# A change to a kernel

A Trainium2 kernel in raw Bass. Each change is traced through the code before it is run; then its result is given, and at the end why.

## The inputs

From the reference program:

~~~python
D_MODEL = 1024
BATCH = 1
SEQ = 512
DEPTH = 2
CHUNK = 64
D_FF = 2816
D_CONV = 512
CONV_WIDTH = 31
GLA_HEADS = 4
GLA_DK = 64
GLA_DV = 128
D_GLA = GLA_HEADS * GLA_DV
D_MIX = D_CONV + D_GLA
GATE_RANK = 16
GATE_TAU = 16.0
N_MOD = 9
EPS = 1e-6
SPLITS = (D_CONV, 2 * D_CONV, 2 * D_CONV + GLA_HEADS * GLA_DK, 2 * D_CONV + 2 * GLA_HEADS * GLA_DK, 2 * D_CONV + 2 * GLA_HEADS * GLA_DK + D_GLA, 2 * D_CONV + 2 * GLA_HEADS * GLA_DK + 2 * D_GLA)
D_IN = SPLITS[-1] + GATE_RANK
kernel_name = 'hybrid_conformer_gla_macaron'
_drawn_inputs = setup_inputs
def setup_inputs(seed: int = 0) -> dict:
    key = jax.random.key(seed)
    ks = jax.random.split(key, 26)
    L = DEPTH
    def nrm(k, shape, scale):
        return jax.random.normal(k, shape, jnp.float32) * scale
    return {
        'x': nrm(ks[0], (BATCH, SEQ, D_MODEL), 1.0),
        'c': nrm(ks[1], (BATCH, D_MODEL), 1.0),
        'w_ada': nrm(ks[2], (L, D_MODEL, N_MOD * D_MODEL), 0.5 * D_MODEL ** -0.5),
        'b_ada': nrm(ks[3], (L, N_MOD * D_MODEL), 0.02),
        'g_norm_ffn1': 1.0 + nrm(ks[4], (L, D_MODEL), 0.02),
        'w_ffn1_in': nrm(ks[5], (L, D_MODEL, 2 * D_FF), D_MODEL ** -0.5),
        'w_ffn1_out': nrm(ks[6], (L, D_FF, D_MODEL), D_FF ** -0.5),
        'g_norm_mix': 1.0 + nrm(ks[7], (L, D_MODEL), 0.02),
        'w_in': nrm(ks[8], (L, D_MODEL, D_IN), D_MODEL ** -0.5),
        'w_dw': nrm(ks[9], (L, CONV_WIDTH, D_CONV), CONV_WIDTH ** -0.5),
        'b_dw': nrm(ks[10], (L, D_CONV), 0.02),
        'g_conv_ln': 1.0 + nrm(ks[11], (L, D_CONV), 0.02),
        'b_conv_ln': nrm(ks[12], (L, D_CONV), 0.02),
        'w_gate_up': nrm(ks[13], (L, GATE_RANK, GLA_HEADS * GLA_DK), GATE_RANK ** -0.5),
        'b_gate': nrm(ks[14], (L, GLA_HEADS * GLA_DK), 0.02),
        'g_gla_norm': 1.0 + nrm(ks[15], (L, GLA_HEADS, GLA_DV), 0.02),
        'w_out': nrm(ks[16], (L, D_MIX, D_MODEL), D_MIX ** -0.5),
        'g_norm_ffn2': 1.0 + nrm(ks[17], (L, D_MODEL), 0.02),
        'w_ffn2_in': nrm(ks[18], (L, D_MODEL, 2 * D_FF), D_MODEL ** -0.5),
        'w_ffn2_out': nrm(ks[19], (L, D_FF, D_MODEL), D_FF ** -0.5),
        'g_norm_final': 1.0 + nrm(ks[20], (D_MODEL,), 0.02),
        'w_ada_final': nrm(ks[21], (D_MODEL, 2 * D_MODEL), 0.5 * D_MODEL ** -0.5),
        'b_ada_final': nrm(ks[22], (2 * D_MODEL,), 0.02),
    }
def setup_inputs(seed=0):
    import zlib
    import numpy as np
    out = dict(_drawn_inputs(seed))
    spreads = {}
    factors = {'g_norm_ffn1': 8.0,
     'g_norm_mix': 6.582,
     'b_dw': 53.677,
     'g_conv_ln': 64.0,
     'b_conv_ln': 64.0,
     'b_gate': 8.0,
     'g_gla_norm': 8.0,
     'g_norm_ffn2': 8.0,
     'g_norm_final': 9.134,
     'b_ada_final': 2.767}
    for name, (base, spread) in spreads.items():
        noise = np.random.default_rng([zlib.crc32(name.encode()), seed]).standard_normal(out[name].shape)
        drawn = base * np.exp(spread * noise) if base else spread * noise
        out[name] = jnp.asarray(drawn.astype(out[name].dtype))
    for name, factor in factors.items():
        out[name] = (out[name] * factor).astype(out[name].dtype)
    return out
~~~

## The kernel

This version passes the check below. Parts that the changes do not touch are left out, as marked.

~~~python
from contextlib import ExitStack
import concourse.bass as bass
from concourse import mybir
F32 = mybir.dt.float32
F32R = mybir.dt.float32r
U32 = mybir.dt.uint32
ALU = mybir.AluOpType
ACT = mybir.ActivationFunctionType
P = 128
LAYERS = 2
D = 1024
T = 512
# ... lines 13 to 16 left out
EPS = 1e-6
HEADS = 4
CHUNK = 64
# ... lines 20 to 25 stand in the diff
D_IN = 2576
KU, CU = 4, 256
AHEAD = 4
# ... lines 29 to 48 left out
def trunk(nc, xT, cT, w_ada, b_adaT, g_normT, w_ffn1_in, w_ffn1_out, w_in, w_glr, w_ffn2_in, w_ffn2_out, w_out,
# ... lines 50 to 55 left out
    with ExitStack() as ctx:
        def sem(name):
            return ctx.enter_context(nc.semaphore(name))
# ... lines 59 to 68 left out
        h_hi = place("h_hi", [P, DK, T], F32R)
        h_lo = place("h_lo", [P, DK, T], F32R)
# ... lines 71 to 75 left out
        tmp = place("tmp", [P, 3, T])
        ssq = place("ssq", [P, T])
        inv = place("inv", [P, TB])
        ones = place("ones", [P, P])
        eps = place("eps", [P, 1])
        ident = place("ident", [P, P])
        mask_f = place("mask_f", [P, P])
        mask_b = place("mask_b", [P, P])
# ... lines 84 to 96 left out
        PAD = TAPS - 1
        glu = place("glu", [P, CK, PAD + T], F32, mix_map)
        conv = place("conv", [P, CK, T], F32, mix_map)
        bc = place("bc", [P, 2, T], F32, mix_map)
        k_bwd = place("k_bwd", [P, 2, T], F32, mix_map)
        k_fwd = place("k_fwd", [P, 2, T], F32, mix_map)
        k_end = place("k_end", [P, 2, T], F32, mix_map)
        q_fwd = place("q_fwd", [P, 2, T], F32, mix_map)
# ... lines 105 to 108 left out
        prod = place("prod", [P, 3, T], F32, [mix_map[0]])
        state = place("state", [P, 2, NCHUNK - 1, P], F32, mix_map)
        r_act = place("r_act", [P, HEADS, T], F32, mix_map)
# ... lines 112 to 122 left out
        b_dw, g_ln, b_ln, b_gate, g_gla = (cols[:, a:b] for a, b in ((0, 4), (4, 8), (8, 12), (12, 14), (14, 18)))
        bank = [ctx.enter_context(nc.psum_tensor(f"bank{i}", [P, T], F32)) for i in range(8)]
        IN_GATE, IN_UP, OUT_A, OUT_B = (0, 1), (2, 3), (4, 5), (6, 7)
        ADA_BANK_IN, ADA_BANK_OUT, STAT, SPREAD = 6, 2, 1, 7
# ... lines 127 to 157 left out
        gate_ready = sem("gate_ready")
        final_ready = sem("final_ready")
        stored = sem("stored")
# ... lines 161 to 168 stand in the diff
        glr_done = sem("glr_done")
        glr_out = sem("glr_out")
        z_done = sem("z_done")
# ... lines 172 to 178 left out
        r_out = sem("r_out")
        att_mm = sem("att_mm")
        att_sel = sem("att_sel")
# ... lines 182 to 184 left out
        st = sem("st")
        o_mm = sem("o_mm")
        o_sq = sem("o_sq")
        o_gated = sem("o_gated")
# ... lines 189 to 193 left out
        o_norm = sem("o_norm")
        y_round = sem("y_round")
        y_ready = sem("y_ready")
        mean_mm = sem("mean_mm")
        centred = sem("centred")
        c_sq = sem("c_sq")
        var_mm = sem("var_mm")
        ln_root = sem("ln_root")
        ln_inv = sem("ln_inv")
# ... lines 203 to 208 stand in the diff
            return (q_bwd if h < 2 else k_fwd)[:, h % 2, :]
        block = ctx.enter_context(nc.Block())
        @block.sync
        def _(sp):
            sp.dma_start(c_act[:], cT).then_inc(par_loaded, 16)
            sp.dma_start(b_ada[:], b_adaT).then_inc(par_loaded, 16)
            sp.dma_start(g_norm[:], g_normT).then_inc(par_loaded, 16)
# ... lines 216 to 255 left out
        def _(pool):
# ... lines 257 to 269 left out
            pool.affine_select(out=mask_f[:], in_=mask_f[:], compare_op=ALU.is_ge, fill=0.0, base=0,
                               pattern=[[1, P]], channel_multiplier=-1).then_inc(const_ready, 1)
            pool.affine_select(out=mask_b[:], in_=mask_b[:], compare_op=ALU.is_ge, fill=0.0, base=-1,
                               pattern=[[-1, P]], channel_multiplier=1).then_inc(const_ready, 1)
            pool.wait_ge(const_ready, 8)
            pool.memset(mask_f[0:CHUNK, CHUNK:P], 0.0).then_inc(const_ready, 1)
            pool.memset(mask_b[CHUNK:P, 0:CHUNK], 0.0).then_inc(const_ready, 1)
            pool.memset(mask_b[0:CHUNK, CHUNK:P], 0.0).then_inc(const_ready, 1)
            with pool.Fori(0, LAYERS) as l:
# ... lines 279 to 286 left out
                pool.dma_start(up_w[:], w_gate_up[:, bass.ds(l, 1), :].rearrange("r l c -> r (l c)")).then_inc(mixp_loaded, 16)
                pool.memset(glu[:, :, 0:PAD], 0.0).then_inc(built, 1)
                pool.memset(att[:], 0.0).then_inc(built, 1)
# ... lines 290 to 302 stand in the diff
        def _(pe):
            def three(out, a_hi, a_lo, b_hi, b_lo, first, last):
                nc.tensor.matmul(out, a_hi, b_hi, start=first, stop=False)
                nc.tensor.matmul(out, a_hi, b_lo, start=False, stop=False)
                return nc.tensor.matmul(out, a_lo, b_hi, start=False, stop=last)
            def unit(u, slot, banks, rhs_hi, rhs_lo, k0, total):
                pe.wait_ge(w_split, u + 1 + AHEAD)
                for k in range(KU):
                    for m in range(2):
                        mm = three(bank[banks[m]][:], w_hi[:, slot, k, m * P:(m + 1) * P], w_lo[:, slot, k, m * P:(m + 1) * P],
                                   rhs_hi[:, k0 + k, :], rhs_lo[:, k0 + k, :], k0 + k == 0, k0 + k == total - 1)
                mm.then_inc(w_used, 1)
            def unit_as_ready(u, slot, banks, rhs_hi, rhs_lo, k0, total, rounded, split, at, tiles=KU,
                              ends_pair=False):
                pe.wait_ge(w_split, u + 1 + AHEAD)
                for k in range(tiles):
                    first, last = k0 + k == 0, k0 + k == total - 1
                    w = [(w_hi[:, slot, k, m * P:(m + 1) * P], w_lo[:, slot, k, m * P:(m + 1) * P]) for m in range(2)]
                    pe.wait_ge(rounded, at + k + 1)
                    for m in range(2):
                        nc.tensor.matmul(bank[banks[m]][:], w[m][0], rhs_hi[:, k0 + k, :], start=first, stop=False)
                        nc.tensor.matmul(bank[banks[m]][:], w[m][1], rhs_hi[:, k0 + k, :], start=False, stop=False)
                    pe.wait_ge(split, at + k + 1)
                    for m in range(2):
                        mm = nc.tensor.matmul(bank[banks[m]][:], w[m][0], rhs_lo[:, k0 + k, :], start=False, stop=last)
# ... lines 328 to 330 left out
            def unit_by_tile(u, slot, banks, rhs_hi, rhs_lo, k0, tiles=KU):
                pe.wait_ge(w_split, u + 1 + AHEAD)
                for m in range(2):
                    for k in range(tiles):
                        mm = three(bank[banks[m]][:], w_hi[:, slot, k, m * P:(m + 1) * P], w_lo[:, slot, k, m * P:(m + 1) * P],
# ... lines 336 to 339 left out
            def ada_flush(blk, into):
                pe.wait_ge(ada_mac, (blk - ADA_PRE + 1) * DK + ADA_SLOTS)
                pe.wait_ge(mod_ready, blk)
                for n in range(DK):
                    mm = nc.tensor.matmul(bank[into][:, n:n + 1], ada_acc[:, n * P:(n + 1) * P], ones[:, 0:1],
                                          start=True, stop=True)
                mm.then_inc(ada_sum, 1)
            def column_sums(into, col, src, first, last):
                for b in range(TB):
                    mm = nc.tensor.matmul(bank[into][:, col + b:col + b + 1], src[:, b * P:(b + 1) * P], ones[:, 0:1],
                                          start=first and b == 0, stop=last, skip_group_check=True)
                return mm
# ... lines 352 to 397 left out
            def mixer(l):
# ... lines 399 to 408 left out
                for k in range(DK):
                    mm = three(bank[0][0:RANK, :], glr_hi[:, k, :], glr_lo[:, k, :], h_hi[:, k, :], h_lo[:, k, :],
# ... lines 411 to 415 left out
                for t in range(2):
                    mm = nc.tensor.matmul(bank[t][:], up_w[:, t * P:(t + 1) * P], glr[:], start=True, stop=True)
# ... lines 418 to 423 left out
                for half in range(2):
                    for c in range(2):
                        pe.wait_ge(w_split, base + 12 + 2 * half + c + 1 + AHEAD)
                        slot = 2 * half + c
                        for tb in range(TB):
                            for k in range(KU):
                                kk = c * KU + k
                                mm = three(bank[vbank[tb]][:, half * CU:(half + 1) * CU],
                                           h_hi[:, kk, tb * P:(tb + 1) * P], h_lo[:, kk, tb * P:(tb + 1) * P],
                                           w_hi[:, slot, k, :], w_lo[:, slot, k, :], kk == 0, kk == DK - 1)
                        mm.then_inc(w_used, 1)
                pe.wait_ge(qk_done, l * 10 + 10)
                for t in range(2):
                    for b in range(TB):
                        mm = nc.tensor.transpose(bank[4 + t][:, b * P:(b + 1) * P], k_end[:, t, b * P:(b + 1) * P], ident[:])
                    mm.then_inc(kT_mm, 1)
                for c in range(2):
                    unit(base + 16 + c, c, (2, 3), h_hi, h_lo, c * KU, DK)
                def scores(h):
                    t, s = h // 2, h % 2
                    rows = slice(CHUNK * s, CHUNK * s + CHUNK)
                    fwd, bwd = (6, 7) if s == 0 else (0, 1)
                    for kk, qq, into in ((k_fwd, q_fwd, fwd), (k_bwd, q_bwd, bwd)):
                        for b in range(TB):
                            mm = nc.tensor.matmul(bank[into][:, b * P:(b + 1) * P], kk[rows, t, b * P:(b + 1) * P],
                                                  qq[rows, t, b * P:(b + 1) * P], start=True, stop=True)
                    mm.then_inc(att_mm, 1)
                pe.wait_ge(v_out, l * TB + TB)
                scores(0)
# ... lines 453 to 482 stand in the diff
                            for b in range(TB - odd):
                                rows = slice(CHUNK * odd, CHUNK * odd + CHUNK)
                                mm = nc.tensor.matmul(
                                    bank[6 - 2 * t + odd][CHUNK * s:CHUNK * s + CHUNK, b * P:(b + 1) * P],
# ... lines 487 to 504 stand in the diff
                pe.wait_ge(o_gated, l * HEADS + 1)
                for h in range(HEADS):
                    pe.wait_ge(o_sq, l * HEADS + h + 1)
                    mm = column_sums(0, h * TB, o_square(h), h == 0, h == HEADS - 1)
                mm.then_inc(oss_mm, 1)
                pe.wait_ge(w_split, out + 1 + 1 + AHEAD)
                def conv_half(k):
                    for m in range(2):
                        mm = three(bank[6 + m][:], w_hi[:, 1, k, m * P:(m + 1) * P], w_lo[:, 1, k, m * P:(m + 1) * P],
                                   h_hi[:, k, :], h_lo[:, k, :], k == 0, False)
                    return mm
                conv_half(0)
                conv_half(1)
                for h in range(HEADS):
                    pe.wait_ge(o_diag, l * HEADS + h + 1)
                    nc.tensor.matmul(bank[h][:], ones[:], att[:, h, :], start=True, stop=True).then_inc(o_spread, 1)
                conv_half(2)
                conv_half(3).then_inc(w_used, 1)
                unit_as_ready(out + 2, 2, (4, 5), h_hi, h_lo, KU, DK, y_round, y_ready, l * DK + CK,
                              ends_pair=True)
                unit_by_tile(out + 3, 3, (6, 7), h_hi, h_lo, KU)
                unit(out + 4, 0, (0, 1), h_hi, h_lo, 0, DK)
                unit_by_tile(out + 5, 1, (0, 1), h_hi, h_lo, KU)
# ... lines 528 to 530 left out
            for b in range(ADA_PRE):
# ... lines 532 to 534 left out
                for n in range(DK):
                    mm = nc.tensor.matmul(bank[ADA_BANK_IN][:, n:n + 1], ada_acc[:, n * P:(n + 1) * P], ones[:, 0:1],
# ... lines 537 to 544 left out
        def _(act):
# ... lines 546 to 565 left out
            def ffn(l, f):
# ... lines 567 to 570 left out
                def in_block(b, first):
# ... lines 572 to 581 left out
                    for i in range(2):
                        act.wait_ge(g_ready, done + 2 * b + i + 1)
                        nc.scalar.activation(g_hi[:, bass.ds(2 * b + i, 1), :].rearrange("p k t -> p (k t)"), tmp[:, i, :],
                                             ACT.Copy).then_inc(g_round, 1)
# ... lines 586 to 592 left out
                        def step(m):
                            q = i * OUT_UNITS + m + AHEAD
                            tiles = FK % KU if q % OUT_UNITS == OUT_UNITS - 1 else KU
                            split(grp + BLOCKS + j * (2 * OUT_UNITS // AHEAD), q, tiles)
# ... lines 597 to 601 left out
            def mixer(l):
                n = l * 3 + 1
                grp = l * (LAYER_UNITS // AHEAD) + MIX_BASE // AHEAD
# ... lines 605 to 620 stand in the diff
                step(1)
                act.wait_ge(mixp_loaded, l * 64 + 64)
                nc.scalar.activation(glr_hi[:], glr_raw[:], ACT.Copy).then_inc(glrw_round, 1)
# ... lines 624 to 626 left out
                for i in range(2):
                    nc.scalar.activation(tmp[:, i, :], bank[2 + i][:], ACT.Sigmoid).then_inc(sig_done, 1)
                step(4)
                act.wait_ge(built, l * BUILDS + BUILDS)
                act.wait_ge(glu_done, l * CK + 2)
                products(1, 0, 4)
                for u in range(5, 8):
                    step(u)
                    if u < 7:
                        products(1, 4 * (u - 4), 4 * (u - 3))
                for i in range(2):
                    nc.scalar.activation(tmp[:, i, :], bank[6 + i][:], ACT.Sigmoid).then_inc(sig_done, 1)
                products(1, 12, 16)
                act.wait_ge(glr_done, l + 1)
                nc.scalar.activation(glr[:], bank[0][0:RANK, :], ACT.Copy).then_inc(glr_out, 1)
                products(1, 16, 18)
# ... lines 643 to 648 left out
                for t in range(2):
                    act.wait_ge(soft, l * 8 + 1 + t)
                    nc.scalar.activation(k_bwd[:, t, :], k_fwd[:, t, :], ACT.Abs).then_inc(soft, 1)
                for t in range(2):
                    act.wait_ge(soft, l * 8 + 3 + t)
                    nc.scalar.activation(k_bwd[:, t, :], k_bwd[:, t, :], ACT.Exp, scale=-1.0).then_inc(soft, 1)
                for t in range(2):
                    act.wait_ge(soft, l * 8 + 5 + t)
                    nc.scalar.activation(k_bwd[:, t, :], k_bwd[:, t, :], ACT.Ln, bias=1.0).then_inc(soft, 1)
                products(1, 21, 25)
                step(10)
                for t in range(2):
                    act.wait_ge(diff, l * 2 + t + 1)
                    ends = bc[:, t, :].rearrange("p (c j) -> p c j", j=CHUNK)[:, :, CHUNK - 1:CHUNK]
                    nc.scalar.activation(k_bwd[:, t, :], bc[:, t, :], ACT.Exp, scale=1.0 / TAU).then_inc(exps, 1)
                    nc.scalar.activation(k_fwd[:, t, :], bc[:, t, :], ACT.Exp, scale=-1.0 / TAU).then_inc(exps, 1)
                    nc.scalar.activation(k_end[:, t, :], k_end[:, t, :], ACT.Exp, scale=1.0 / TAU).then_inc(exps, 1)
                    nc.scalar.activation(end_exp[:, t, :], ends, ACT.Exp, scale=1.0 / TAU).then_inc(exps, 1)
                products(1, 25, 28)
                step(11)
                products(1, 28, 31)
# ... lines 670 to 698 stand in the diff
                                         scale=g_ln[:, i:i + 1]).then_inc(c_act_done, 1)
# ... lines 700 to 708 stand in the diff
                step(20)
                for h in range(HEADS):
                    act.wait_ge(o_norm, l * HEADS + h + 1)
                    nc.scalar.activation(h_hi[:, CK + h, :], v[:, h, :], ACT.Copy).then_inc(y_round, 1)
                step(21)
                for p_, steps in enumerate(((22,), (23,), (24, 25), (26, 27))):
                    for u in steps[:-1]:
                        step(u)
                    for t in range(2):
                        square(2 * p_ + t, t, DK + l * 3 * DK + DK, (n + 1) * DK)
# ... lines 719 to 721 left out
            nc.scalar.activation(c_act[:], c_act[:], ACT.Silu).then_inc(c_ready, 1)
            act.wait_ge(x_loaded, 16)
            act.wait_ge(w_split, AHEAD)
            for k in range(DK):
                if k >= 1:
                    act.wait_ge(ssq_ready, k)
                nc.scalar.activation(tmp[:, k % 2, :], x[:, k, :], ACT.Square).then_inc(sq_ready, 1)
# ... lines 729 to 740 left out
        def _(dve):
# ... lines 742 to 760 left out
            def on_diagonals(out, column):
                return nc.vector.tensor_tensor(out.rearrange("p (b i) -> p b i", i=P),
                                               ident[:].rearrange("p (o i) -> p o i", o=1).to_broadcast([P, TB, P]),
                                               column.rearrange("p (b o) -> p b o", o=1).to_broadcast([P, TB, P]), ALU.mult)
            def inv_rms(n, scale_at, mods):
                dve.wait_ge(mod_ready, mods)
                nc.vector.scalar_tensor_tensor(gain[:], mod[:, scale_at, :], 1.0,
                                               g_norm[:, bass.ds(n, 1), :].rearrange("p a k -> p (a k)"), ALU.add,
                                               ALU.mult).then_inc(gain_ready, 1)
                dve.wait_ge(rms_root, n + 1)
                nc.vector.reciprocal(inv[:], inv[:]).then_inc(rms_step, 1)
                dve.wait_ge(rms_step, 2 * n + 1)
                on_diagonals(ssq[:], inv[:]).then_inc(rms_step, 1)
                dve.wait_ge(gain_ready, n + 1)
                dve.wait_ge(spread, n + 1)
            def scale_x(n, k):
                nc.vector.scalar_tensor_tensor(tmp[:, k % 3, :], x[:, k, :], gain[:, k:k + 1], bank[SPREAD][:], ALU.mult,
                                               ALU.mult).then_inc(xn_ready, 1)
            def norm(n, shift, scale_at, mods):
                inv_rms(n, scale_at, mods)
                for k in range(DK + 1):
# ... lines 782 to 785 left out
                    if k >= 1:
                        dve.wait_ge(h_round, n * DK + k)
                        nc.vector.scalar_tensor_tensor(h_lo[:, k - 1, :], tmp[:, (k - 1) % 3, :], mod[:, shift, k - 1:k],
                                                       h_hi[:, k - 1, :].bitcast(F32), ALU.add, ALU.subtract).then_inc(h_ready, 1)
            def add_squares(slot, at):
# ... lines 791 to 799 stand in the diff
            def ffn(l, f):
                n = l * 3 + 2 * f
                grp = l * (LAYER_UNITS // AHEAD) + FFN_BASE[f] // AHEAD
                done = (l * 2 + f) * FK
                norm(n, 6 * f, 6 * f + 1, l * N_MOD + ADA_PRE + f * (ADA_IN + ADA_OUT))
                def in_block(b, blk, k0):
# ... lines 806 to 811 left out
                    for i in range(2):
                        dve.wait_ge(silu_done, done + 2 * b + i + 1)
                        nc.vector.tensor_tensor(tmp[:, i, :], tmp[:, i, :], bank[IN_UP[i]][:], ALU.mult).then_inc(g_ready, 1)
                    for i in range(2):
                        m = bass.ds(2 * b + i, 1)
                        dve.wait_ge(g_round, done + 2 * b + i + 1)
                        nc.vector.tensor_tensor(g_lo[:, m, :].rearrange("p k t -> p (k t)"), tmp[:, i, :],
# ... lines 819 to 825 left out
                    if f == 0:
                        finish_ada(blk, ADA_BANK_IN, j + ADA_PRE)
# ... lines 828 to 834 stand in the diff
                        def step(m):
                            q = i * OUT_UNITS + m + AHEAD
                            tiles = FK % KU if q % OUT_UNITS == OUT_UNITS - 1 else KU
                            split(grp + BLOCKS + j * (2 * OUT_UNITS // AHEAD), q, tiles)
# ... lines 839 to 842 left out
                        dve.wait_ge(gate_ready, l * 8 + 5 * f + 3)
# ... lines 844 to 853 left out
            def mixer(l):
                n = l * 3 + 1
                grp = l * (LAYER_UNITS // AHEAD) + MIX_BASE // AHEAD
                def step(u):
                    split(grp, u + AHEAD)
                def conv_taps(tile, first, last):
                    for j in range(first, last):
                        win, w = glu[:, tile, j:j + T], w_dw[:, tile, j:j + 1]
# ... lines 862 to 870 stand in the diff
                dve.wait_ge(glrw_round, l + 1)
                nc.vector.tensor_tensor(glr_lo[:], glr_raw[:], glr_hi[:].bitcast(F32), ALU.subtract).then_inc(glrw_split, 1)
                step(2)
                step(3)
                for i in range(2):
                    dve.wait_ge(sig_done, l * CK + i + 1)
                    nc.vector.tensor_tensor(glu[:, i, PAD:PAD + T], tmp[:, i, :], bank[i][:], ALU.mult).then_inc(glu_done, 1)
                dve.wait_ge(built, l * BUILDS + BUILDS)
                dve.wait_ge(glu_done, l * CK + 2)
                for u in range(4, 7):
                    step(u)
                    conv_taps(0, 5 * (u - 4), 5 * (u - 3))
                step(7)
                for i in range(2):
# ... lines 885 to 893 stand in the diff
                                                   ALU.subtract).then_inc(logsig, 1)
                for t in range(2):
                    dve.wait_ge(logsig, l * 2 + t + 1)
                    nc.vector.tensor_tensor_scan(bc[:, t, :], restart[:], q_fwd[:, t, :], 0.0, ALU.mult, ALU.add).then_inc(scanned, 1)
                for t in range(2):
                    dve.wait_ge(scanned, l * 2 + t + 1)
                    b3 = bc[:, t, :].rearrange("p (c j) -> p c j", j=CHUNK)
                    nc.vector.tensor_tensor(k_end[:, t, :].rearrange("p (c j) -> p c j", j=CHUNK),
# ... lines 902 to 908 stand in the diff
                        nc.vector.scalar_tensor_tensor(out[:, t, :], bank[2 + t][:], CHUNK ** -0.5, ex[:, t, :], ALU.mult,
                                                       ALU.mult).then_inc(qk_done, 1)
                step(11)
# ... lines 912 to 921 stand in the diff
                        nc.vector.copy_predicated(att[:, h, :].rearrange("p (b i) -> p b i", i=P), where,
                                                  bank[b][:].rearrange("p (b i) -> p b i", i=P)).then_inc(att_sel, 1)
# ... lines 924 to 954 stand in the diff
                        if c == 0:
                            ins = nc.vector.tensor_copy(state[:, t, 0, :], u)
                        else:
                            dve.wait_ge(st, (l * 2 + t) * (NCHUNK - 1) + c)
# ... lines 959 to 968 stand in the diff
                                                   ALU.mult).then_inc(o_gated, 1)
                dve.wait_ge(o_root, l + 1)
                nc.vector.reciprocal(inv_o[:], inv_o[:]).then_inc(o_inv, 1)
                dve.wait_ge(o_inv, l + 1)
                for h in range(HEADS):
                    on_diagonals(att[:, h, :], inv_o[:, h, :]).then_inc(o_diag, 1)
                step(20)
                for h in range(HEADS + 1):
                    if h < HEADS:
                        dve.wait_ge(o_spread, l * HEADS + h + 1)
                        nc.vector.tensor_tensor(v[:, h, :], v[:, h, :], bank[h][:], ALU.mult).then_inc(o_norm, 1)
                    if h:
                        dve.wait_ge(y_round, l * DK + CK + h)
                        nc.vector.tensor_tensor(h_lo[:, CK + h - 1, :], v[:, h - 1, :], h_hi[:, CK + h - 1, :].bitcast(F32),
                                                ALU.subtract).then_inc(y_ready, 1)
                step(21)
                dve.wait_ge(gate_ready, l * 8 + 5)
                for p_, steps in enumerate(((22,), (23,), (24, 25), (26, 27))):
                    for u in steps[:-1]:
# ... lines 988 to 997 left out
            nc.vector.memset(ssq[:], 0.0).then_inc(ada_mac, ADA_SLOTS)
            nc.vector.memset(gain[:, 0:1], 0.0).then_inc(x_ready, DK)
            nc.vector.memset(tmp[:, 1, :], 0.0).then_inc(w_split, AHEAD)
            dve.wait_ge(ada_mac, ADA_SLOTS)
            dve.wait_ge(w_split, AHEAD)
            for k in range(DK):
# ... lines 1004 to 1006 left out
                nc.vector.tensor_tensor(ssq[:], ssq[:], tmp[:, 1 - k % 2, :], ALU.add).then_inc(ssq_ready, 1)
# ... lines 1008 to 1066 left out
~~~

## The check

Each version is built for the chip and then run in the instruction-level simulator with its race detector on. The run must end, and the outputs must be finite and agree with the reference within bounds. A version can fail by a data race, a semaphore race, a deadlock, NaN or inf, wrong values, a read of memory that it has not written, or a refusal by the build. The simulator fills memory that was never written with NaN and refuses most reads of bytes that still belong to an earlier tile.

## Change 1, to the kernel above

~~~diff
--- before.py
+++ after.py
@@ -20,6 +20,7 @@
 NCHUNK = T // CHUNK
 TB = T // P
 TAPS = 31
+HEAD_TAPS = 10
 CK = 4
 RANK = 16
 TAU = 16.0
@@ -161,8 +162,12 @@
         built = sem("built")
         sig_done = sem("sig_done")
         glu_done = sem("glu_done")
-        tap_done = sem("tap_done")
+        tap_done = {i: sem(f"tap_done{i}") for i in (0, 2, 3)}
+        tap_total = {0: TAPS, 2: TAPS, 3: HEAD_TAPS}
+        pair_sum = sem("pair_sum")
+        sq_sum = sem("sq_sum")
         prod_ready = sem("prod_ready")
+        PROD = (TAPS, TAPS - HEAD_TAPS)
         pool_tap = sem("pool_tap")
         glrw_round = sem("glrw_round")
         glrw_split = sem("glrw_split")
@@ -203,6 +208,7 @@
         ln_spread = sem("ln_spread")
         ln_done = sem("ln_done")
         c_act_done = sem("c_act_done")
+        POOL_TAPS = sum(PROD) - 1
         BUILDS = 4
         CONSTS = 11
         def o_square(h):
@@ -290,13 +296,14 @@
                 by_chunk = restart[:].rearrange("p (c j) -> p c j", j=CHUNK)
                 pool.memset(by_chunk[:, :, 0:1], 0.0).then_inc(built, 1)
                 pool.memset(by_chunk[:, :, 1:CHUNK], 1.0).then_inc(built, 1)
-                for s, i in enumerate((1, 3)):
-                    for j in range(1, TAPS):
-                        a = s * (TAPS - 1) + j - 1
-                        pool.wait_ge(prod_ready, l * 2 * TAPS + s * TAPS + j + 1)
-                        if a:
-                            pool.wait_ge(pool_tap, l * 2 * (TAPS - 1) + a)
-                        pool.tensor_tensor(conv[:, i, :], conv[:, i, :], prod[:, a % 3, :], ALU.add).then_inc(pool_tap, 1)
+                for a in range(POOL_TAPS):
+                    pool.wait_ge(prod_ready, l * sum(PROD) + a + 2)
+                    if a == TAPS - 1:
+                        pool.wait_ge(tap_done[3], l * HEAD_TAPS + HEAD_TAPS)
+                    if a:
+                        pool.wait_ge(pool_tap, l * POOL_TAPS + a)
+                    i = 1 if a < TAPS - 1 else 3
+                    pool.tensor_tensor(conv[:, i, :], conv[:, i, :], prod[:, a % 3, :], ALU.add).then_inc(pool_tap, 1)
                 with pool.Fori(0, ADA_OUT) as j:
                     load_ada(l * N_MOD + j + (ADA_PRE + ADA_IN + ADA_OUT))
         @block.tensor
@@ -453,30 +460,34 @@
                 scores(1)
                 pe.wait_ge(kT_out, l * 2 + 2)
                 unit(base + 18, 2, (4, 5), h_hi, h_lo, 0, DK)
-                pe.wait_ge(r_out, l * HEADS + 2)
-                pe.wait_ge(tap_done, (l + 1) * 2 * TAPS)
-                pe.wait_ge(pool_tap, (l + 1) * 2 * (TAPS - 1))
-                for i in range(CK):
-                    mm = nc.tensor.matmul(bank[2][:], ones[:], conv[:, i, :], start=i == 0, stop=i == CK - 1)
-                mm.then_inc(mean_mm, 1)
                 pe.wait_ge(att_sel, l * 8 + 4)
                 scores(2)
                 scores(3)
                 unit(base + 19, 3, (4, 5), h_hi, h_lo, KU, DK)
-                for i in range(CK):
-                    pe.wait_ge(c_sq, l * CK + i + 1)
-                    mm = column_sums(3, 0, glu[:, i, PAD:PAD + T], i == 0, i == CK - 1)
-                mm.then_inc(var_mm, 1)
+                pe.wait_ge(r_out, l * HEADS + 2)
+                pe.wait_ge(pair_sum, l + 1)
+                nc.tensor.matmul(bank[2][:], ones[:], tmp[:, 0, :], start=True, stop=False)
+                pe.wait_ge(tap_done[2], (l + 1) * TAPS)
+                nc.tensor.matmul(bank[2][:], ones[:], conv[:, 2, :], start=False, stop=False)
+                pe.wait_ge(pool_tap, (l + 1) * POOL_TAPS)
+                nc.tensor.matmul(bank[2][:], ones[:], conv[:, 3, :], start=False, stop=True).then_inc(mean_mm, 1)
                 def within(h):
                     for b in range(TB):
                         nc.tensor.matmul(bank[h][:, b * P:(b + 1) * P], v[:, b, h * P:(h + 1) * P],
                                          att[:, h, b * P:(b + 1) * P], start=b == 0, stop=False, skip_group_check=True)
+                def from_states(h):
+                    t, s = h // 2, h % 2
+                    rows = slice(CHUNK * s, CHUNK * s + CHUNK)
+                    pe.wait_ge(st, (l * 2 + t + 1) * (NCHUNK - 1))
+                    for c in range(1, NCHUNK):
+                        mm = nc.tensor.matmul(bank[h][:, c * CHUNK:(c + 1) * CHUNK], state[rows, t, c - 1, :],
+                                              q_fwd[rows, t, c * CHUNK:(c + 1) * CHUNK], start=False, stop=c == NCHUNK - 1,
+                                              skip_group_check=True)
+                    mm.then_inc(o_mm, 1)
                 pe.wait_ge(att_sel, l * 8 + 8)
                 pe.wait_ge(r_out, l * HEADS + HEADS)
                 within(0)
                 within(1)
-                pe.wait_ge(ln_inv, l * 2 + 2)
-                nc.tensor.matmul(bank[2][:], ones[:], bc[:, 0, :], start=True, stop=True).then_inc(ln_spread, 1)
                 for t in range(2):
                     for odd in range(2):
                         for s in range(2):
@@ -487,18 +498,19 @@
                                     k_endT[rows, t, b * P + CHUNK * s:b * P + CHUNK * s + CHUNK],
                                     v[rows, b, (2 * t + s) * P:(2 * t + s + 1) * P], start=True, stop=True)
                     mm.then_inc(u_mm, 1)
+                pe.wait_ge(sq_sum, l * 2 + 2)
+                column_sums(3, 0, glu[:, 0, PAD:PAD + T], True, False)
+                pe.wait_ge(c_sq, l * CK + CK)
+                column_sums(3, 0, glu[:, 3, PAD:PAD + T], False, True).then_inc(var_mm, 1)
+                from_states(0)
+                pe.wait_ge(ln_inv, l * 2 + 2)
+                nc.tensor.matmul(bank[3][:], ones[:], bc[:, 0, :], start=True, stop=True).then_inc(ln_spread, 1)
+                from_states(1)
+                within(2)
+                from_states(2)
                 pe.wait_ge(ln_done, l * CK + CK)
-                within(2)
                 within(3)
-                for h in range(HEADS):
-                    t, s = h // 2, h % 2
-                    rows = slice(CHUNK * s, CHUNK * s + CHUNK)
-                    pe.wait_ge(st, (l * 2 + t + 1) * (NCHUNK - 1))
-                    for c in range(1, NCHUNK):
-                        mm = nc.tensor.matmul(bank[h][:, c * CHUNK:(c + 1) * CHUNK], state[rows, t, c - 1, :],
-                                              q_fwd[rows, t, c * CHUNK:(c + 1) * CHUNK], start=False, stop=c == NCHUNK - 1,
-                                              skip_group_check=True)
-                    mm.then_inc(o_mm, 1)
+                from_states(3)
                 out = base + ZIN_UNITS
                 pe.wait_ge(y_ready, l * DK + CK)
                 unit(out, 0, (4, 5), h_hi, h_lo, 0, DK)
@@ -605,16 +617,15 @@
                 def step(u):
                     split(grp, u + AHEAD)
                 def products(tile, first, last):
-                    s = tile // 2
                     for j in range(first, last):
                         win, w = glu[:, tile, j:j + T], w_dw[:, tile, j:j + 1]
                         if j == 0:
                             nc.scalar.activation(conv[:, tile, :], win, ACT.Identity, bias=b_dw[:, tile:tile + 1],
                                                  scale=w).then_inc(prod_ready, 1)
                             continue
-                        a = s * (TAPS - 1) + j - 1
+                        a = j - 1 if tile == 1 else TAPS - 1 + j - HEAD_TAPS
                         if a >= 3:
-                            act.wait_ge(pool_tap, l * 2 * (TAPS - 1) + a - 2)
+                            act.wait_ge(pool_tap, l * POOL_TAPS + a - 2)
                         nc.scalar.activation(prod[:, a % 3, :], win, ACT.Copy, scale=w).then_inc(prod_ready, 1)
                 norm(n, 3)
                 step(0)
@@ -670,29 +681,33 @@
                 for u in range(12, 16):
                     step(u)
                     if u < 15:
-                        products(3, 5 * (u - 12), 5 * (u - 11))
+                        products(3, HEAD_TAPS + 4 * (u - 12), HEAD_TAPS + 4 * (u - 11))
                 for tb, b in enumerate((6, 7, 0, 1)):
                     nc.scalar.activation(v[:, tb, :], bank[b][:], ACT.Copy).then_inc(v_out, 1)
                 for t in range(2):
                     act.wait_ge(kT_mm, l * 2 + t + 1)
                     nc.scalar.activation(k_endT[:, t, :], bank[4 + t][:], ACT.Copy).then_inc(kT_out, 1)
-                products(3, 15, 20)
+                products(3, HEAD_TAPS + 12, HEAD_TAPS + 14)
                 step(16)
-                products(3, 20, 26)
+                products(3, HEAD_TAPS + 14, HEAD_TAPS + 17)
                 step(17)
                 for i in range(2):
                     nc.scalar.activation(r_act[:, i, :], bank[2 + i][:], ACT.Silu).then_inc(r_out, 1)
-                products(3, 26, 31)
+                products(3, HEAD_TAPS + 17, TAPS)
                 step(18)
+                step(19)
+                for i in range(2):
+                    nc.scalar.activation(r_act[:, 2 + i, :], bank[4 + i][:], ACT.Silu).then_inc(r_out, 1)
                 for i in range(CK):
                     act.wait_ge(centred, l * CK + i + 1)
                     nc.scalar.activation(glu[:, i, PAD:PAD + T], conv[:, i, :], ACT.Square).then_inc(c_sq, 1)
-                step(19)
-                for i in range(2):
-                    nc.scalar.activation(r_act[:, 2 + i, :], bank[4 + i][:], ACT.Silu).then_inc(r_out, 1)
+                def square_head(h):
+                    act.wait_ge(o_mm, l * HEADS + h + 1)
+                    nc.scalar.activation(o_square(h), bank[h][:], ACT.Square).then_inc(o_sq, 1)
                 act.wait_ge(var_mm, l + 1)
                 nc.scalar.activation(inv[:], bank[3][:, 0:TB], ACT.Sqrt, bias=eps[:, 0:1],
                                      scale=1.0 / (CK * P)).then_inc(ln_root, 1)
+                square_head(0)
                 for i in range(CK):
                     act.wait_ge(ln_done, l * CK + i + 1)
                     nc.scalar.activation(conv[:, i, :], conv[:, i, :], ACT.Silu, bias=b_ln[:, i:i + 1],
@@ -700,9 +715,8 @@
                 for i in range(CK):
                     act.wait_ge(c_act_done, l * CK + i + 1)
                     nc.scalar.activation(h_hi[:, i, :], conv[:, i, :], ACT.Copy).then_inc(y_round, 1)
-                for h in range(HEADS):
-                    act.wait_ge(o_mm, l * HEADS + h + 1)
-                    nc.scalar.activation(o_square(h), bank[h][:], ACT.Square).then_inc(o_sq, 1)
+                for h in range(1, HEADS):
+                    square_head(h)
                 act.wait_ge(oss_mm, l + 1)
                 nc.scalar.activation(inv_o[:].rearrange("p h b -> p (h b)"), bank[0][:, 0:HEADS * TB], ACT.Sqrt,
                                      bias=eps[:, 0:1], scale=1.0 / P).then_inc(o_root, 1)
@@ -791,9 +805,8 @@
                 dve.wait_ge(sq_ready, at)
                 dve.wait_ge(ssq_ready, at)
                 nc.vector.tensor_tensor(ssq[:], ssq[:], tmp[:, 1 - slot, :], ALU.add).then_inc(ssq_ready, 1)
-            def clear_sums():
-                nc.vector.memset(ssq[:], 0.0).then_inc(gate_ready, 1)
-                nc.vector.memset(tmp[:, 1, :], 0.0).then_inc(gate_ready, 1)
+            def clear(what):
+                nc.vector.memset(what, 0.0).then_inc(gate_ready, 1)
             def update(m, b, gate_col):
                 xm = x[:, bass.ds(m, 1), :].rearrange("p k t -> p (k t)")
                 nc.vector.scalar_tensor_tensor(xm, bank[b][:], gate_col, xm, ALU.mult, ALU.add).then_inc(x_ready, 1)
@@ -828,7 +841,8 @@
                 dve.wait_ge(mod_ready, l * N_MOD + ADA_PRE + ADA_IN + f * ADA_OUT)
                 nc.vector.tensor_scalar(gate[:], mod[:, 2 + 6 * f, :], 0.5, None, ALU.mult).then_inc(gate_ready, 1)
                 dve.wait_ge(g_split, done + FK)
-                clear_sums()
+                clear(ssq[:])
+                clear(tmp[:, 1, :])
                 with dve.Fori(0, PAIRS // 2) as j:
                     blk = l * N_MOD + j + ADA_PRE + ADA_IN + f * ADA_OUT
                     for i in range(2):
@@ -862,9 +876,9 @@
                         if j == 0:
                             ins = nc.vector.tensor_scalar(conv[:, tile, :], win, w, b_dw[:, tile:tile + 1], ALU.mult, ALU.add)
                         else:
-                            dve.wait_ge(tap_done, l * 2 * TAPS + tile // 2 * TAPS + j)
+                            dve.wait_ge(tap_done[tile], l * tap_total[tile] + j)
                             ins = nc.vector.scalar_tensor_tensor(conv[:, tile, :], win, w, conv[:, tile, :], ALU.mult, ALU.add)
-                        ins.then_inc(tap_done, 1)
+                        ins.then_inc(tap_done[tile], 1)
                 norm(n, 3, 4, l * N_MOD + ADA_PRE + ADA_IN + ADA_OUT)
                 step(0)
                 step(1)
@@ -885,9 +899,12 @@
                     dve.wait_ge(sig_done, l * CK + 2 + i + 1)
                     nc.vector.tensor_tensor(glu[:, 2 + i, PAD:PAD + T], tmp[:, i, :], bank[4 + i][:], ALU.mult).then_inc(glu_done, 1)
                 conv_taps(0, 15, 20)
+                conv_taps(3, 0, 5)
                 step(8)
                 conv_taps(0, 20, 23)
+                conv_taps(3, 5, 7)
                 step(9)
+                conv_taps(0, 23, 30)
                 for t in range(2):
                     dve.wait_ge(soft, l * 8 + 7 + t)
                     nc.vector.scalar_tensor_tensor(q_fwd[:, t, :], k_fwd[:, t, :], 0.0, k_bwd[:, t, :], ALU.min,
@@ -902,7 +919,8 @@
                                             b3[:, :, CHUNK - 1:CHUNK].to_broadcast([P, NCHUNK, CHUNK]), b3,
                                             ALU.subtract).then_inc(diff, 1)
                 step(10)
-                conv_taps(0, 23, 27)
+                conv_taps(0, 30, TAPS)
+                conv_taps(3, 7, HEAD_TAPS)
                 dve.wait_ge(exps, l * 8 + 8)
                 for t in range(2):
                     for out, ex in ((q_fwd, k_bwd), (q_bwd, k_fwd)):
@@ -912,10 +930,14 @@
                 for t in range(2):
                     for ex in (k_bwd, k_fwd, k_end):
                         nc.vector.tensor_tensor(ex[:, t, :], ex[:, t, :], bank[4 + t][:], ALU.mult).then_inc(qk_done, 1)
-                conv_taps(0, 27, 31)
-                for u in range(12, 18):
+                conv_taps(2, 0, 4)
+                for u in range(12, 16):
                     step(u)
-                    conv_taps(2, 5 * (u - 12), min(5 * (u - 11), TAPS - 2))
+                    conv_taps(2, 4 + 5 * (u - 12), 4 + 5 * (u - 11))
+                step(16)
+                dve.wait_ge(tap_done[0], (l + 1) * TAPS)
+                dve.wait_ge(pool_tap, l * POOL_TAPS + TAPS - 1)
+                nc.vector.tensor_tensor(tmp[:, 0, :], conv[:, 0, :], conv[:, 1, :], ALU.add).then_inc(pair_sum, 1)
                 def select(mask, heads, banks):
                     for h, b in zip(heads, banks):
                         where = mask[:].bitcast(U32).rearrange("p (o i) -> p o i", o=1).to_broadcast([P, TB, P])
@@ -924,31 +946,7 @@
                 def centre(i):
                     nc.vector.scalar_tensor_tensor(conv[:, i, :], bank[2][:], -1.0 / (CK * P), conv[:, i, :], ALU.mult,
                                                    ALU.add).then_inc(centred, 1)
-                dve.wait_ge(att_mm, l * HEADS + 2)
-                conv_taps(2, TAPS - 2, TAPS - 1)
-                select(mask_f, (0, 1), (6, 0))
-                dve.wait_ge(att_sel, l * 8 + 2)
-                conv_taps(2, TAPS - 1, TAPS)
-                select(mask_b, (0, 1), (7, 1))
-                step(18)
-                dve.wait_ge(mean_mm, l + 1)
-                centre(0)
-                centre(1)
-                dve.wait_ge(att_mm, l * HEADS + HEADS)
-                centre(2)
-                select(mask_f, (2, 3), (6, 0))
-                dve.wait_ge(att_sel, l * 8 + 6)
-                centre(3)
-                select(mask_b, (2, 3), (7, 1))
-                step(19)
-                dve.wait_ge(ln_root, l + 1)
-                nc.vector.reciprocal(inv[:], inv[:]).then_inc(ln_inv, 1)
-                dve.wait_ge(ln_inv, l * 2 + 1)
-                on_diagonals(bc[:, 0, :], inv[:]).then_inc(ln_inv, 1)
-                dve.wait_ge(ln_spread, l + 1)
-                for i in range(CK):
-                    nc.vector.tensor_tensor(conv[:, i, :], conv[:, i, :], bank[2][:], ALU.mult).then_inc(ln_done, 1)
-                for t in range(2):
+                def states(t):
                     dve.wait_ge(u_mm, l * 2 + t + 1)
                     for c in range(NCHUNK - 1):
                         u = bank[6 - 2 * t + c % 2][:, (c // 2) * P:(c // 2 + 1) * P]
@@ -959,10 +957,43 @@
                             ins = nc.vector.scalar_tensor_tensor(state[:, t, c, :], state[:, t, c - 1, :], end_exp[:, t, c:c + 1],
                                                                  u, ALU.mult, ALU.add)
                         ins.then_inc(st, 1)
+                dve.wait_ge(att_mm, l * HEADS + 2)
+                conv_taps(2, 24, 25)
+                select(mask_f, (0, 1), (6, 0))
+                dve.wait_ge(att_sel, l * 8 + 2)
+                conv_taps(2, 25, 26)
+                select(mask_b, (0, 1), (7, 1))
+                step(17)
+                conv_taps(2, 26, TAPS)
+                step(18)
+                dve.wait_ge(att_mm, l * HEADS + HEADS)
+                clear(ssq[:])
+                select(mask_f, (2, 3), (6, 0))
+                dve.wait_ge(att_sel, l * 8 + 6)
+                clear(tmp[:, 1, :])
+                select(mask_b, (2, 3), (7, 1))
+                step(19)
+                dve.wait_ge(mean_mm, l + 1)
+                for i in range(CK):
+                    centre(i)
+                dve.wait_ge(c_sq, l * CK + 2)
+                first = glu[:, 0, PAD:PAD + T]
+                nc.vector.tensor_tensor(first, first, glu[:, 1, PAD:PAD + T], ALU.add).then_inc(sq_sum, 1)
+                dve.wait_ge(c_sq, l * CK + 3)
+                dve.wait_ge(sq_sum, l * 2 + 1)
+                nc.vector.tensor_tensor(first, first, glu[:, 2, PAD:PAD + T], ALU.add).then_inc(sq_sum, 1)
+                states(0)
+                dve.wait_ge(ln_root, l + 1)
+                nc.vector.reciprocal(inv[:], inv[:]).then_inc(ln_inv, 1)
+                dve.wait_ge(ln_inv, l * 2 + 1)
+                on_diagonals(bc[:, 0, :], inv[:]).then_inc(ln_inv, 1)
+                states(1)
+                dve.wait_ge(ln_spread, l + 1)
+                for i in range(CK):
+                    nc.vector.tensor_tensor(conv[:, i, :], conv[:, i, :], bank[3][:], ALU.mult).then_inc(ln_done, 1)
                 for i in range(CK):
                     dve.wait_ge(y_round, l * DK + i + 1)
                     nc.vector.tensor_tensor(h_lo[:, i, :], conv[:, i, :], h_hi[:, i, :].bitcast(F32), ALU.subtract).then_inc(y_ready, 1)
-                clear_sums()
                 for h in range(HEADS):
                     dve.wait_ge(o_sq, l * HEADS + h + 1)
                     nc.vector.scalar_tensor_tensor(v[:, h, :], bank[h][:], g_gla[:, h:h + 1], r_act[:, h, :], ALU.mult,
~~~

### Trace

1. Hunks in order.
 - Constants and semaphores: `HEAD_TAPS = 10`; `tap_done` becomes three semaphores (tiles 0, 2, 3); `pair_sum` and `sq_sum` are new; `PROD = (31, 21)`, `POOL_TAPS = 51`.
 - Pool: one loop over 51 adds into `conv` tiles 1 and 3, through `prod[a % 3]`.
 - PE: the mean (bank 2) moves after unit 19 and reads `tmp[:, 0, :]`, conv 2 and conv 3. The variance sums (bank 3) move after the u matmuls. The LN spread moves to bank 3. `from_states(h)` is interleaved with `within(2)` and `within(3)`.
 - ACT: `products(3, ...)` starts at tap 10, `step(19)` and the `r_act` 2, 3 copies come before the squares, and `square_head(0)` moves ahead of the LN Silu.
 - DVE: `clear` replaces `clear_sums`; tile 3 taps 0..9 are new; `pair_sum` and `sq_sum` adds are new; `states(t)` is split; LN multiplies read bank 3.

2. Tap counts. Tile 0 after the u = 4..6 loop has 15, then 15-20, 20-23, 23-30, 30-31: 31. Tile 3: 0-5, 5-7, 7-10: 10. Tile 2: 0-4, four times 5 to 24, then 24, 25, 26-31: 31. Waits `l * tap_total[tile] + j` match in both layers.

3. Product counts. ACT tile 3: 10-14, 14-18, 18-22, 22-24, 24-27, 27-31, so 21, and 52 per layer with tile 1. Pool a=0 waits 2 (tap 1), a=29 waits 31 (tap 30), a=30 waits 32 (tile 3 tap 10), a=50 waits 52. ACT's `a = TAPS - 1 + j - HEAD_TAPS` gives 30 at j=10 and 50 at j=30. Slot reuse waits a-2 adds, which covers add a-3. Consistent.

4. Does Pool touch conv 3 before the DVE head taps end? At a=30 it waits `tap_done[3]` at l*10+10, all ten. Could that close a cycle? DVE issues taps 7..9 after `step(10)`, before waiting `exps`, so nothing there depends on tile 3 products. No cycle.

5. Does DVE tap 0 of tile 3 read `glu` tile 3 before its own write lands? Between them is `conv_taps(0, 15, 20)`; tap 16 waits for tap 15, which was issued after the glu writes. The Trainium skill describes the Vector queue as strict FIFO, with a completion semaphore making a read-after-write safe. The pad was covered by the earlier `built` wait. Closed.

6. `pair_sum`: DVE waits `tap_done[0]` at 31(l+1) and `pool_tap` at 51l+30, exactly tile 1's 30 adds. `tmp[:, 0, :]` last held a sigmoid that DVE itself consumed. PE reads it after `pair_sum`. The next printed ACT write of that slot is the late `square`, behind `centred` and therefore behind `mean_mm`. Closed.

7. `gate_ready`: FFN 1 gives 1+2, the mixer 2, FFN 2 gives 1+2: 8 per layer, matching waits l*8+5 and l*8+5f+3. Clearing `tmp[:, 1, :]` early is after its glu read and before its use in the update squares.

8. Deadlock around the mean. PE needs `att_sel` 4, which DVE gives after `step(16)`, the pair add, and taps 24, 25; `step(16)` needs only unit 16. `step(18)` on DVE follows `att_sel` 4, and unit 18 is already ahead of PE's `att_sel` wait. `att_sel` 8 needs scores 2 and 3, issued after `att_sel` 4. PE unit 19, then the mean; tap 30 of tile 2 is before `step(18)` on DVE. It proceeds.

9. Variance. DVE adds glu 1 after c_sq 2, glu 2 after c_sq 3 and `sq_sum` 1. PE waits `sq_sum` 2l+2, starts bank 3, then adds glu 3 after c_sq 4. Bank 3's old reader is the `r_act` 0, 1 pair, covered by `r_out`. The spread into bank 3 waits `ln_inv` 2, which follows `ln_root`, the reader of bank 3. `within(3)` waits `ln_done` 4, after DVE's reads of bank 3. `within(2)` writes bank 2 after `ln_inv`, and the centres precede that on DVE. Banks are ordered.

10. States. `from_states(0)` waits st 7, given by `states(0)` before DVE waits `ln_root`. `from_states(2)` waits st 14, given by `states(1)` before `ln_spread`. No cycle. The bits in each bank are cleared once by `within`'s b=0 matmul, and later columns accumulate properly.

11. What does the earlier `o_sq` release? In the version before, `within(2)` and `within(3)` were issued before any `from_states` work, so `o_mm` 1 followed every `within` read of `v`. Now PE order is: within 0, within 1, u matmuls, variance, states 0 (`o_mm` 1), spread, states 1 (`o_mm` 2), within 2, states 2 (`o_mm` 3), wait `ln_done`, within 3, states 3 (`o_mm` 4).

12. Each `within(h)` reads `v[:, b, h * P:(h + 1) * P]` for b = 0..3. So `within(3)` reads columns 384..511 of `v[:, 0, :]`, and `within(2)` reads columns 256..383.

13. DVE's gating then does `dve.wait_ge(o_sq, l * HEADS + h + 1)` and `nc.vector.scalar_tensor_tensor(v[:, h, :], bank[h][:], ...)`. At l=0, h=0 it overwrites all 512 columns of `v[:, 0, :]` once `o_sq` is 1. `square_head(0)` gives that 1 after `o_mm` 1, ahead of both remaining `within` calls.

14. Does another DVE wait cover them? Before the gating DVE waits `ln_spread` (PE point before states 1) and `y_round` 1..4. Those come from ACT copies after `c_act_done`, after Silu on `ln_done`; that ACT chain waits on no PE event later than `o_mm` 1. `ln_done` also releases `within(3)`, so it is a common ancestor, not an order between them. No printed wait puts `within(3)`'s reads before the write of `v[:, 0, :]`.

15. `within(2)` is likewise signalled only by `o_mm` 3. For h=1, `o_sq` 2 comes from `o_mm` 2, which also precedes both, so `v[:, 1, :]` is exposed too. For h=2, `o_mm` 3 covers within 2 but not within 3. Only h=3 is fully ordered.

16. Could timing hide it? ACT has the Silu and copy passes to do after `ln_done` while PE has four 128-column matmuls for `within(3)`, so values are probably right. That gap is not a semaphore, and the Trainium skill's overview says engines are independent and synchronise only through semaphores.

17. Other early accesses: `o_square(0)` is `q_bwd` tile 0, last read by scores, before `o_mm` 1 on PE. The `att` diagonals wait for `o_root`, after all heads. Both are fine.

18. Weighing: counts, banks and waits for the mean, variance and states close. One fault remains: DVE's write of `v[:, 0, :]` (then `v[:, 1, :]` and `v[:, 2, :]`) against PE's `within` reads, unordered in the first layer on every schedule. The forecast is a data race in SBUF; values alone would likely survive.

Verdict before the run: it fails with a data race (chance of passing: 8 in 100).

### Result

The version failed with a data race.

~~~text
RaceCondition: Single-core race (core 0)
WRITE(v_82) without proper synchronization with prior op READ(v_82) which is PE instruction #2379, but this WRITE is only synchronized with PE instructions through #2371.
Prior Instruction I-3266 :  PE Matmult out=[dt.float32@bank2_set:[[512, 128], [1, 128]]] in=[dt.float32@att_83_set+1024:[[2048, 128], [1, 128]], dt.float32@v_82_set+256:[[2048, 128], [1, 128]]] start_tensor_calc=True stop_tensor_calc=False tile_size=(128, 128) tile_position=(0, 0) 
Current Instruction I-6993 : DVE TensorScalarPtr wait:S[o_sq]>=R[DVE_tmp_6522] out=[dt.float32@v_82_set:[[2048, 128], [1, 512]]] in=[dt.float32@bank0_set:[[512, 128], [1, 512]], dt.float32@cols_91_set+14:[[18, 128], [1, 1]], dt.float32@r_act_87_set:[[2048, 128], [1, 512]]] op0=AluOpType.mult reverse0=False op1=AluOpType.mult reverse1=False apply_transpose=False is_tensor_scalar_addr=False is_scalar_tensor_tensor=True is_tensor_tensor_scan=False negate_second_output=False  update:S[o_gated]++1
  Fi
~~~

## Trying a fix

Steps 13 to 15 found this. Bank 2, `att_83` at 1024 and `v_82` at 256 name the b = 0 matmul of `within(2)`, #2379. The DVE write of `v[:, 0, :]` is ordered only through #2371, which fits the `ln_spread` matmul. The gating must wait for o_mm 4, which covers both late `within` calls.

~~~diff
--- before.py
+++ after.py
@@ -995,4 +995,5 @@
                     dve.wait_ge(y_round, l * DK + i + 1)
                     nc.vector.tensor_tensor(h_lo[:, i, :], conv[:, i, :], h_hi[:, i, :].bitcast(F32), ALU.subtract).then_inc(y_ready, 1)
+                dve.wait_ge(o_mm, l * HEADS + HEADS)
                 for h in range(HEADS):
                     dve.wait_ge(o_sq, l * HEADS + h + 1)
~~~

`o_mm` 4 sits on the last matmul of `from_states(3)`, after every `within` read, so no write of `v` can precede one. Past the `ln_spread` matmul, which DVE has already waited for, PE needs only `ln_done` 4 and `st` 14 to reach it, and DVE gives both before the new wait, so no cycle appears. `o_mm` has four increments per layer, all from PE. The remaining risk is a second fault in the moved mean, variance or clears, or in left-out lines; the printed orders of those appear closed. Chance of passing: 90 in 100.

The patched version passed the check.

The run confirms that a wait for `o_mm` 4 ahead of the gating loop clears the race; the patched version was not run on a chip. It cures the fault. It gives up gating heads 0 to 2 beside `from_states(3)`, which does not read `v`. "The gating must wait for o_mm 4" is too strong: to protect `v`, the gating need only follow the last matmul of `within(3)`, and a wait on a semaphore that this matmul increments would do; that form was not run.

## Why change 1 failed

The deciding rule comes from the Trainium skill's overview page: engines run independently and synchronise only through semaphores, and unsynchronised access is a real hazard. In the passing kernel both late `within` calls stood before the loop that increments `o_mm`, so its first count covered every read of `v`.

On a chip. A chip could therefore feed gated values to a `within` matmul. PE may usually win on time; that is not run.

The trace in hindsight. The forecast was right, with the real cause; steps 11 to 15 decided it. Step 14 is false where it says "that ACT chain waits on no PE event later than `o_mm` 1": it waits on `ln_done`, which DVE gives only after `ln_spread`, issued after `o_mm` 1. That event still precedes `within(2)`, so the finding stands. The first run settles the pair for h = 0. The exposed writes at h = 1 and h = 2 were not reported; in the patched version the one wait before the loop orders them too. Step 16's "values are probably right" is a guess, not run. Step 8's slot needs rest on the left-out body of `split`.

To carry over. When matmuls are interleaved so that a per-head completion count fires earlier, list every buffer overwritten behind that count and check that all reads by the later heads, not only that head's own, precede it.
